# A change to a kernel

A Trainium2 kernel in Tile for eight cores. Each change is traced through the code before it is run; then its result is given, and at the end why.

## The inputs

From the reference program:

~~~python
D_MODEL = 1024
BATCH = 1
SEQ = 1024
DEPTH = 1
SSM_D_INNER = D_MODEL
SSM_HEAD_DIM = 64
SSM_HEADS = SSM_D_INNER // SSM_HEAD_DIM
SSM_GROUPS = 4
SSM_STATE = 128
SSM_CONV = 4
SSM_CHUNK = 128
SSM_CONV_DIM = SSM_D_INNER + 2 * SSM_GROUPS * SSM_STATE
ATT_D = D_MODEL
ATT_HEAD_DIM = 64
ATT_HEADS = ATT_D // ATT_HEAD_DIM
ATT_BLOCK = 128
RMS_EPS = 1e-6
IN_SPLITS = (SSM_D_INNER, SSM_CONV_DIM, SSM_HEADS, ATT_D, ATT_D, ATT_D, ATT_HEADS, ATT_D, D_MODEL, D_MODEL)
IN_COLS = SSM_D_INNER + SSM_CONV_DIM + SSM_HEADS + 4 * ATT_D + ATT_HEADS + 2 * D_MODEL
kernel_name = 'hybrid_ssd_fox_gated_merge'
_drawn_inputs = setup_float32
def setup_float32(seed: int = 0) -> dict:
    key = jax.random.key(0)
    ks = jax.random.split(key, 16)
    f32 = jnp.float32
    nl = DEPTH
    nrm = jax.random.normal
    x = nrm(ks[0], (BATCH, SEQ, D_MODEL), f32)
    pre_norm_g = 1.0 + 0.05 * nrm(ks[1], (nl, D_MODEL), f32)
    w_in = nrm(ks[2], (nl, D_MODEL, IN_COLS), f32) * D_MODEL ** -0.5
    conv_w = nrm(ks[3], (nl, SSM_CONV, SSM_CONV_DIM), f32) * SSM_CONV ** -0.5
    conv_b = 0.02 * nrm(ks[4], (nl, SSM_CONV_DIM), f32)
    dt0 = jnp.exp(jax.random.uniform(ks[5], (nl, SSM_HEADS), f32, minval=math.log(1e-3), maxval=math.log(1e-1)))
    dt_bias = dt0 + jnp.log(-jnp.expm1(-dt0))
    a_log = jnp.log(jax.random.uniform(ks[6], (nl, SSM_HEADS), f32, minval=1.0, maxval=16.0))
    d_skip = 1.0 + 0.1 * nrm(ks[7], (nl, SSM_HEADS), f32)
    ssm_norm_g = 1.0 + 0.05 * nrm(ks[8], (nl, SSM_D_INNER), f32)
    fgate_b = jax.random.uniform(ks[9], (nl, ATT_HEADS), f32, minval=1.0, maxval=4.0)
    w_branch_ssm = nrm(ks[10], (nl, SSM_D_INNER, D_MODEL), f32) * SSM_D_INNER ** -0.5
    w_branch_att = nrm(ks[11], (nl, ATT_D, D_MODEL), f32) * ATT_D ** -0.5
    w_out = nrm(ks[12], (nl, D_MODEL, D_MODEL), f32) * D_MODEL ** -0.5
    post_norm_g = 1.0 + 0.05 * nrm(ks[13], (nl, D_MODEL), f32)
    return {'x': x, 'pre_norm_g': pre_norm_g, 'w_in': w_in, 'conv_w': conv_w, 'conv_b': conv_b,
            'dt_bias': dt_bias, 'a_log': a_log, 'd_skip': d_skip, 'ssm_norm_g': ssm_norm_g,
            'fgate_b': fgate_b, 'w_branch_ssm': w_branch_ssm, 'w_branch_att': w_branch_att,
            'w_out': w_out, 'post_norm_g': post_norm_g}
def setup_float32(seed=0):
    import zlib
    import numpy as np
    out = dict(_drawn_inputs(seed))
    spreads = {}
    factors = {'conv_b': 2.977}
    for name, (base, spread) in spreads.items():
        noise = np.random.default_rng([zlib.crc32(name.encode()), seed]).standard_normal(out[name].shape)
        drawn = base * np.exp(spread * noise) if base else spread * noise
        out[name] = __import__('jax').numpy.asarray(drawn.astype(out[name].dtype))
    for name, factor in factors.items():
        out[name] = (out[name] * factor).astype(out[name].dtype)
    return out
def setup_inputs():
    return {k: jnp.asarray(v).astype(jnp.bfloat16) for k, v in setup_float32(0).items()}
~~~

## The kernel

This version passes the check below.

~~~python
import concourse.bass as bass
import concourse.tile as tile
from concourse import mybir
F32 = mybir.dt.float32
BF = mybir.dt.bfloat16
ACT = mybir.ActivationFunctionType
ALU = mybir.AluOpType
AX = mybir.AxisListType
T = 1024
KT = 8
EPS = 1e-6
O_Z, O_XS, O_B, O_C, O_DT = 0, 1024, 2048, 2560, 3072
O_Q, O_K, O_V, O_F, O_ZA, O_GS, O_GA = 3088, 4112, 5136, 6160, 6176, 7200, 8224
def input_shard_spec():
    c8 = ("core_a", "core_b", "hbm")
    return {
        "dt_bias": (None, c8),
        "a_log": (None, c8),
        "d_skip": (None, c8),
        "fgate_b": (None, c8),
    }
def kernel(tc: tile.TileContext, ins: dict, outs: list) -> None:
    nc = tc.nc
    x, w_in, out = ins["x"], ins["w_in"], outs[0]
    pid = nc.partition_id()
    grp = pid // 2
    groups = [list(range(8))]
    with (
        tc.sbuf_pool(name="sb", bufs=1) as sb,
        tc.psum_pool(name="ps", bufs=1) as ps,
    ):
        _n = [0]
        def S(shape, dt=BF, tag=None, bufs=1):
            _n[0] += 1
            return sb.tile(shape, dt, name=f"t{_n[0]}", tag=tag or f"t{_n[0]}", bufs=bufs)
        def P1(shape=(128, 512), dt=F32):
            _n[0] += 1
            return ps.tile(list(shape), dt, name=f"p{_n[0]}", tag="b1", bufs=2)
        def PM(shape=(128, 512), dt=F32):
            _n[0] += 1
            return ps.tile(list(shape), dt, name=f"p{_n[0]}", tag="mm", bufs=2)
        def P2(shape=(128, 1024), dt=F32):
            _n[0] += 1
            return ps.tile(list(shape), dt, name=f"p{_n[0]}", tag="b2", bufs=2)
        x2 = x[0]
        win = w_in[0]
        def load_cols(eng, off, n, idx, width=None, tag=None):
            t = S([128, KT, width or n], tag=tag)
            eng.dma_start(
                out=t[:, :, 0:n],
                in_=win[:, bass.ds(idx * n + off, n)].rearrange("(k p) c -> p k c", p=128),
            )
            return t
        xb = [S([128, 1024], BF, tag=f"pk{b}", bufs=2) for b in range(8)]
        for b in range(8):
            (nc.sync if b % 2 == 0 else nc.scalar).dma_start(out=xb[b][:], in_=x2[b * 128:(b + 1) * 128, :])
        ident = S([128, 128])
        nc.vector.memset(ident[:], 0.0)
        nc.gpsimd.affine_select(out=ident[:], in_=ident[:], compare_op=ALU.not_equal, fill=1.0, base=0, pattern=[[-1, 128]], channel_multiplier=1)
        pre_g = S([128, KT], F32)
        nc.gpsimd.dma_start(out=pre_g[:], in_=ins["pre_norm_g"][0].rearrange("(k p) -> p k", p=128))
        wv = load_cols(nc.sync, O_V, 128, pid, width=132)
        nc.gpsimd.dma_start(out=wv[:, :, 128:130], in_=win[:, bass.ds(pid * 2 + O_DT, 2)].rearrange("(k p) c -> p k c", p=128))
        nc.gpsimd.dma_start(out=wv[:, :, 130:132], in_=win[:, bass.ds(pid * 2 + O_F, 2)].rearrange("(k p) c -> p k c", p=128))
        hp = S([128, 6], F32)
        for i, nm_ in enumerate(("dt_bias", "fgate_b", "a_log")):
            nc.gpsimd.dma_start(out=hp[:, 2 * i:2 * i + 2], in_=ins[nm_][0:1, :].to_broadcast([128, 2]))
        w_q = load_cols(nc.sync, O_Q, 128, pid, tag="w_q")
        w_k = load_cols(nc.sync, O_K, 128, pid, tag="w_k")
        sm16 = S([128, 16])
        for i, (off, idx) in enumerate([(0, pid), (1024, grp), (1536, grp)]):
            nc.sync.dma_start(out=sm16[:, i * 4:i * 4 + 4], in_=ins["conv_w"][0][:, bass.ds(idx * 128 + off, 128)].rearrange("j c -> c j"))
            nc.sync.dma_start(out=sm16[:, 12 + i:13 + i], in_=ins["conv_b"][0][bass.ds(idx * 128 + off, 128)].unsqueeze(1))
        for h in range(2):
            nc.sync.dma_start(out=sm16[h * 64:(h + 1) * 64, 15:16], in_=ins["d_skip"][0:1, h:h + 1].to_broadcast([64, 1]))
        w_xs = load_cols(nc.sync, O_XS, 128, pid, tag="w_xs")
        w_B = load_cols(nc.sync, O_B, 128, grp, tag="w_B")
        w_C = load_cols(nc.sync, O_C, 128, grp, tag="w_C")
        w_z = load_cols(nc.sync, O_Z, 128, pid, tag="w_z")
        w_za = load_cols(nc.sync, O_ZA, 128, pid, tag="w_za")
        tri = S([128, 128])
        nc.vector.memset(tri[:], 0.0)
        nc.gpsimd.affine_select(out=tri[:], in_=tri[:], compare_op=ALU.is_gt, fill=1.0, base=0, pattern=[[-1, 128]], channel_multiplier=1)
        mask_qk = S([128, 128])
        nc.vector.memset(mask_qk[:], 0.0)
        nc.gpsimd.affine_select(out=mask_qk[:], in_=mask_qk[:], compare_op=ALU.is_ge, fill=-1e30, base=0, pattern=[[-1, 128]], channel_multiplier=1)
        mask_kq = S([128, 128])
        nc.vector.memset(mask_kq[:], 0.0)
        nc.gpsimd.affine_select(out=mask_kq[:], in_=mask_kq[:], compare_op=ALU.is_ge, fill=-1e30, base=0, pattern=[[1, 128]], channel_multiplier=-1)
        sng = S([128, KT], F32)
        nc.gpsimd.dma_start(out=sng[:], in_=ins["ssm_norm_g"][0].rearrange("(k p) -> p k", p=128))
        pg_b = S([128, 1024])
        nc.sync.dma_start(out=pg_b[:], in_=ins["post_norm_g"][0:1, :].to_broadcast([128, 1024]))
        w_g = S([128, KT, 2048])
        for k in range(0, KT, 2):
            nc.sync.dma_start(out=w_g[:, k:k + 2, :], in_=win[k * 128:(k + 2) * 128, O_GS:O_GS + 2048].rearrange("(k p) c -> p k c", p=128))
        w_bs = S([128, KT, 1024])
        w_ba = S([128, KT, 1024])
        for t, nm_ in ((w_bs, "w_branch_ssm"), (w_ba, "w_branch_att")):
            for k in range(0, KT, 4):
                nc.sync.dma_start(out=t[:, k:k + 4, :], in_=ins[nm_][0][k * 128:(k + 4) * 128, :].rearrange("(k p) c -> p k c", p=128))
        x_own = S([128, 1024])
        nc.sync.dma_start(out=x_own[:], in_=x2[bass.ds(pid * 128, 128), :])
        nhalf = S([128, 8], F32)
        nc.vector.memset(nhalf[:], -0.5)
        warm = S([128, 1], F32)
        nc.vector.memset(warm[:], 0.0)
        nc.scalar.activation(warm[:], warm[:], ACT.Exp)
        trif = S([128, 128], F32)
        nc.vector.tensor_copy(trif[:], tri[:])
        onesf = S([128, 128], F32)
        nc.vector.memset(onesf[:], 1.0)
        ones = S([128, 128])
        nc.vector.memset(ones[:], 1.0)
        vx = S([128, 8, 2, 65])
        nc.vector.memset(vx[:, :, :, 64], 1.0)
        lfp = S([128, 8, 2], F32)
        nc.vector.memset(lfp[:, 0, :], 0.0)
        QA = [S([128, T]) for _ in range(2)]
        KA = [S([128, T]) for _ in range(2)]
        for h in range(2):
            nc.vector.memset(QA[h][64:97, :], 0.0)
            nc.vector.memset(KA[h][64:97, :], 0.0)
            nc.vector.memset(QA[h][64:67, :], 1.0)
            nc.vector.memset(KA[h][96:97, :], 1.0)
        raws = [S([128, 3 + T]) for _ in range(3)]
        for r_ in raws:
            nc.vector.memset(r_[:, 0:3], 0.0)
        ys_r = S([128, 8, 128])
        ya_r = S([128, 8, 128])
        hT = S([128, KT, T], tag="hT")
        ssx = S([128, 8], F32)
        rsx = S([128, 8], F32)
        junk_a = S([128, 1024], tag="junk")
        junk_v = S([128, 1024], tag="yt")
        for b in range(8):
            if b % 2 == 0:
                nc.scalar.activation(junk_a[:], xb[b][:], ACT.Square, accum_out=ssx[:, b:b + 1])
            else:
                nc.vector.scalar_tensor_tensor(out=junk_v[:], in0=xb[b][:], scalar=1.0, in1=xb[b][:], op0=ALU.mult, op1=ALU.mult, accum_out=ssx[:, b:b + 1])
                sl = slice(b - 1, b + 1)
                nc.vector.tensor_scalar(out=rsx[:, sl], in0=ssx[:, sl], scalar1=1024.0 * EPS, scalar2=None, op0=ALU.add)
                nc.gpsimd.tensor_tensor(out=rsx[:, sl], in0=rsx[:, sl], in1=nhalf[:, 0:2], op=ALU.pow)
                for bb in (b - 1, b):
                    nc.vector.tensor_scalar(out=xb[bb][:], in0=xb[bb][:], scalar1=rsx[:, bb:bb + 1], scalar2=32.0, op0=ALU.mult, op1=ALU.mult)
        def transposes(half):
            for k in range(KT):
                pt = (P1 if k % 2 else PM)((128, 512), BF)
                for j in range(4):
                    nc.tensor.transpose(pt[:, j * 128:(j + 1) * 128], xb[half * 4 + j][:, k * 128:(k + 1) * 128], ident[:])
                dst = hT[:, k, half * 512:(half + 1) * 512]
                if k % 2 == 0:
                    nc.scalar.activation(dst, pt[:], ACT.Copy, scale=pre_g[:, k:k + 1])
                else:
                    nc.vector.tensor_scalar(out=dst, in0=pt[:], scalar1=pre_g[:, k:k + 1], scalar2=None, op0=ALU.mult)
        def proj(w, half):
            p = PM()
            for k in range(KT):
                nc.tensor.matmul(p[:], lhsT=w[:, k, :], rhs=hT[:, k, half * 512:(half + 1) * 512], start=(k == 0), stop=(k == KT - 1))
            return p
        u = S([128, 8, 4], F32)
        for half in range(2):
            transposes(half)
            for b in range(half * 4, half * 4 + 4):
                pv = PM()
                for k in range(KT):
                    nc.tensor.matmul(pv[:, 0:132], lhsT=hT[:, k, b * 128:(b + 1) * 128], rhs=wv[:, k, :], start=(k == 0), stop=(k == KT - 1))
                nc.vector.tensor_tensor(out=u[:, b, :], in0=pv[:, 128:132], in1=hp[:, 0:4], op=ALU.add)
                nc.scalar.copy(vx[:, b, :, 0:64], pv[:, 0:128].rearrange("p (h d) -> p h d", h=2))
            sl = slice(half * 512, (half + 1) * 512)
            p = proj(w_q, half)
            nc.scalar.activation(QA[0][0:64, sl], p[0:64, :], ACT.Copy, scale=0.125)
            nc.vector.tensor_scalar(out=QA[1][0:64, sl], in0=p[64:128, :], scalar1=0.125, scalar2=None, op0=ALU.mult)
            p = proj(w_k, half)
            nc.scalar.copy(KA[0][0:64, sl], p[0:64, :])
            nc.vector.tensor_copy(KA[1][0:64, sl], p[64:128, :])
        ua = S([128, 32], F32)
        uf = u[:].rearrange("p b c -> p (b c)")
        nc.scalar.activation(ua[:], uf, ACT.Abs)
        nc.scalar.activation(ua[:], ua[:], ACT.Exp, scale=-1.0)
        nc.scalar.activation(ua[:], ua[:], ACT.Ln, bias=1.0)
        aexp = S([128, 2], F32)
        nc.scalar.activation(aexp[:], hp[:, 4:6], ACT.Exp)
        ua3 = ua[:].rearrange("p (b c) -> p b c", c=4)
        dt = S([128, 8, 2], F32)
        lf = S([128, 8, 2], F32)
        nc.vector.scalar_tensor_tensor(out=lf[:], in0=u[:, :, 2:4], scalar=0.0, in1=ua3[:, :, 2:4], op0=ALU.min, op1=ALU.subtract)
        for b in range(1, 8):
            nc.vector.tensor_tensor(out=lfp[:, b, :], in0=lfp[:, b - 1, :], in1=lf[:, b - 1, :], op=ALU.add)
        nc.vector.scalar_tensor_tensor(out=dt[:], in0=u[:, :, 0:2], scalar=0.0, in1=ua3[:, :, 0:2], op0=ALU.max, op1=ALU.add)
        da = S([128, 8, 2], F32)
        for h in range(2):
            nc.vector.tensor_scalar(out=da[:, :, h], in0=dt[:, :, h], scalar1=aexp[:, h:h + 1], scalar2=-1.0, op0=ALU.mult, op1=ALU.mult)
        def split(src, n, parts):
            res, cur = [], src
            for i in range(parts):
                hi = S([128, n])
                nc.vector.tensor_copy(hi[:], cur)
                res.append(hi)
                if i + 1 < parts:
                    nxt = S([128, n], F32)
                    nc.vector.tensor_tensor(out=nxt[:], in0=cur, in1=hi[:], op=ALU.subtract)
                    cur = nxt[:]
            return res
        pf = P1()
        nc.tensor.matmul(pf[:, 0:16], lhsT=trif[:], rhs=lf[:].rearrange("p b h -> p (b h)"), start=True, stop=False)
        nc.tensor.matmul(pf[:, 0:16], lhsT=onesf[:], rhs=lfp[:].rearrange("p b h -> p (b h)"), start=False, stop=True)
        nf = S([128, 16], F32)
        nc.vector.tensor_scalar(out=nf[:], in0=pf[:, 0:16], scalar1=-1.0, scalar2=None, op0=ALU.mult)
        n3 = split(nf[:], 16, 3)
        nfs = S([128, 2, 8, 3])
        for i in range(3):
            nc.vector.tensor_copy(nfs[:, :, :, i], n3[i][:].rearrange("p (b h) -> p h b", h=2))
        for h in range(2):
            pr = P2()
            for b in range(8):
                nc.tensor.matmul(pr[64:67, b * 128:(b + 1) * 128], lhsT=nfs[:, h, b, :], rhs=ident[:], start=True, stop=True)
            nc.scalar.copy(KA[h][64:67, :], pr[64:67, :])
        sm = S([128, 16], F32)
        nc.vector.tensor_copy(sm[:], sm16[:])
        dg = S([128, 12, 128])
        for i in range(3):
            for j in range(4):
                nc.vector.tensor_scalar(out=dg[:, i * 4 + j, :], in0=ident[:], scalar1=sm[:, i * 4 + j:i * 4 + j + 1], scalar2=None, op0=ALU.mult)
        daf = da[:].rearrange("p b h -> p (b h)")
        dtf = dt[:].rearrange("p b h -> p (b h)")
        d2 = split(daf, 16, 2)
        pcs = P1()
        for i in range(2):
            nc.tensor.matmul(pcs[:, 0:16], lhsT=tri[:], rhs=d2[i][:], start=(i == 0), stop=(i == 1))
        cs = S([128, 16], F32)
        nc.vector.tensor_copy(cs[:], pcs[:, 0:16])
        seg = S([128, 2, T], F32, tag="seg")
        ecs = S([128, 2, T])
        te = S([128, 16], F32)
        dec = S([128, 16], F32)
        for h in range(2):
            for half in range(2):
                pb = P1()
                for c4 in range(4):
                    c = half * 4 + c4
                    for i in range(2):
                        nc.tensor.matmul(pb[:, c4 * 128:(c4 + 1) * 128], lhsT=d2[i][:, c * 2 + h:c * 2 + h + 1].to_broadcast([128, 128]), rhs=tri[:], start=(i == 0), stop=(i == 1))
                nc.scalar.activation(ecs[:, h, half * 512:(half + 1) * 512], pb[:], ACT.Exp)
                for c4 in range(4):
                    c = half * 4 + c4
                    j = c * 2 + h
                    nc.vector.tensor_scalar(out=seg[:, h, c * 128:(c + 1) * 128], in0=pb[:, c4 * 128:(c4 + 1) * 128], scalar1=cs[:, j:j + 1], scalar2=0.0, op0=ALU.subtract, op1=ALU.min)
                ends = pb[:].rearrange("p (c l) -> p c l", l=128)[:, :, 127]
                cs_v = cs[:].rearrange("p (c h) -> p h c", h=2)[:, h, half * 4:(half + 1) * 4]
                nc.vector.tensor_tensor(out=te[:].rearrange("p (c h) -> p h c", h=2)[:, h, half * 4:(half + 1) * 4], in0=ends, in1=cs_v, op=ALU.subtract)
                nc.vector.tensor_copy(dec[:].rearrange("p (c h) -> p h c", h=2)[:, h, half * 4:(half + 1) * 4], ends)
        nc.scalar.activation(te[:], te[:], ACT.Exp)
        nc.scalar.activation(dec[:], dec[:], ACT.Exp)
        decay = S([128, 2, T], tag="dcy")
        for h in range(2):
            nc.scalar.activation(decay[:, h, :], seg[:, h, :], ACT.Exp)
        w2 = S([128, 16], F32)
        nc.vector.tensor_tensor(out=w2[:], in0=te[:], in1=dtf, op=ALU.mult)
        szT = S([128, T])
        szaT = S([128, T])
        nm = [S([128, 8]) for _ in range(2)]
        def maxpass(h, qb):
            p = P2()
            w = (qb + 1) * 128
            for c0 in range(0, w, 512):
                c1 = min(w, c0 + 512)
                last = c1 == w
                nc.tensor.matmul(p[:, c0:c1], lhsT=QA[h][0:67, qb * 128:(qb + 1) * 128], rhs=KA[h][0:67, c0:c1], start=True, stop=not last)
                if last:
                    nc.tensor.matmul(p[:, qb * 128:w], lhsT=ident[:], rhs=mask_qk[:], start=False, stop=True)
            nc.vector.tensor_reduce(out=nm[h][:, qb:qb + 1], in_=p[:, 0:w], op=ALU.max, axis=AX.X, negate=True)
        conv = [S([128, T]) for _ in range(3)]
        for i, w in enumerate((w_xs, w_B, w_C)):
            for half in range(2):
                p = proj(w, half)
                nc.scalar.copy(raws[i][:, 3 + half * 512:3 + (half + 1) * 512], p[:])
                if i * 2 + half < 4:
                    maxpass(0, i * 4 + half * 2)
                    maxpass(0, i * 4 + half * 2 + 1)
            for half in range(2):
                pc = P1()
                for j in range(4):
                    nc.tensor.matmul(pc[:], lhsT=dg[:, i * 4 + j, :], rhs=raws[i][:, j + half * 512:j + half * 512 + 512], start=(j == 0), stop=(j == 3))
                nc.scalar.activation(conv[i][:, half * 512:(half + 1) * 512], pc[:], ACT.Silu, bias=sm[:, 12 + i:13 + i])
        xsT, BT, CT = conv
        def maxrow(h):
            pm = P2()
            for b in range(8):
                nc.tensor.matmul(pm[96:97, b * 128:(b + 1) * 128], lhsT=nm[h][:, b:b + 1], rhs=ident[:], start=True, stop=True)
            nc.vector.tensor_copy(QA[h][96:97, :], pm[96:97, :])
        ptx = P1((128, 1024), BF)
        for c in range(8):
            nc.tensor.transpose(ptx[:, c * 128:(c + 1) * 128], xsT[:, c * 128:(c + 1) * 128], ident[:])
        xdt = S([128, 16, 64], tag="w_xs")
        xde = S([128, 16, 64], tag="w_B")
        px3 = ptx[:].rearrange("p (c f) -> p c f", f=64)
        nc.vector.tensor_tensor(out=xde[:], in0=px3, in1=w2[:].unsqueeze(2).to_broadcast([128, 16, 64]), op=ALU.mult)
        nc.vector.tensor_tensor(out=xdt[:], in0=px3, in1=dtf.unsqueeze(2).to_broadcast([128, 16, 64]), op=ALU.mult)
        ptb = P1((128, 1024), BF)
        for c in range(8):
            nc.tensor.transpose(ptb[:, c * 128:(c + 1) * 128], BT[:, c * 128:(c + 1) * 128], ident[:])
        Bt = S([128, 1024], tag="w_C")
        nc.scalar.copy(Bt[:], ptb[:])
        G, CE = decay, ecs
        cbm = S([128, T], tag="w_q")
        for half in range(2):
            pcb = P1()
            for c4 in range(4):
                c = half * 4 + c4
                nc.tensor.matmul(pcb[:, c4 * 128:(c4 + 1) * 128], lhsT=BT[:, c * 128:(c + 1) * 128], rhs=CT[:, c * 128:(c + 1) * 128], start=True, stop=True)
            nc.vector.tensor_tensor(out=cbm[:, half * 512:(half + 1) * 512].rearrange("p (c l) -> p c l", l=128), in0=pcb[:].rearrange("p (c l) -> p c l", l=128), in1=tri[:].unsqueeze(1).to_broadcast([128, 4, 128]), op=ALU.mult)
        nc.gpsimd.tensor_tensor(out=CE[:, 1, :], in0=CT[:], in1=ecs[:, 1, :], op=ALU.mult)
        nc.vector.tensor_tensor(out=CE[:, 0, :], in0=CT[:], in1=ecs[:, 0, :], op=ALU.mult)
        psts = [P1(), P1()]
        for c in range(8):
            nc.tensor.matmul(psts[c // 4][:, (c % 4) * 128:(c % 4 + 1) * 128], lhsT=Bt[:, c * 128:(c + 1) * 128], rhs=xde[:, 2 * c:2 * c + 2, :].rearrange("p a b -> p (a b)"), start=True, stop=True)
        prevf = S([128, 8, 128], F32, tag="tg")
        prevb = S([128, 8, 128], tag="w_k")
        nc.vector.tensor_copy(prevf[:, 1, :], psts[0][:, 0:128])
        for c in range(2, 8):
            for h in range(2):
                hs = slice(h * 64, (h + 1) * 64)
                j = (c - 1) * 2 + h
                nc.vector.scalar_tensor_tensor(out=prevf[:, c, hs], in0=prevf[:, c - 1, hs], scalar=dec[:, j:j + 1], in1=psts[(c - 1) // 4][:, (c - 1) % 4 * 128 + h * 64:(c - 1) % 4 * 128 + (h + 1) * 64], op0=ALU.mult, op1=ALU.add)
        nc.vector.tensor_copy(prevb[:, 1:8, :], prevf[:, 1:8, :])
        for h in range(2):
            nc.vector.tensor_tensor(out=G[:, h, :], in0=cbm[:], in1=decay[:, h, :], op=ALU.mult)
        for w, o in ((w_z, szT), (w_za, szaT)):
            for half in range(2):
                p = proj(w, half)
                nc.scalar.activation(o[:, half * 512:(half + 1) * 512], p[:], ACT.Silu)
        yT = S([128, T], tag="w_z")
        for half in range(2):
            py = P1()
            for h in range(2):
                hs = slice(h * 64, (h + 1) * 64)
                for c4 in range(4):
                    c = half * 4 + c4
                    o = py[hs, c4 * 128:(c4 + 1) * 128]
                    nc.tensor.matmul(o, lhsT=xdt[:, 2 * c + h, :], rhs=G[:, h, c * 128:(c + 1) * 128], start=True, stop=(c == 0))
                    if c > 0:
                        nc.tensor.matmul(o, lhsT=prevb[:, c, hs], rhs=CE[:, h, c * 128:(c + 1) * 128], start=False, stop=True)
            sl = slice(half * 512, (half + 1) * 512)
            yt = S([128, 512], tag="yt")
            nc.vector.scalar_tensor_tensor(out=yt[:], in0=xsT[:, sl], scalar=sm[:, 15:16], in1=py[:], op0=ALU.mult, op1=ALU.add)
            nc.vector.tensor_tensor(out=yT[:, sl], in0=yt[:], in1=szT[:, sl], op=ALU.mult)
        with tc.collective(replica_groups=groups, shared_outs=[ys_r[:], ya_r[:]], sems=2) as cc:
            cc.remote_dma_broadcast_einops(ys_r[:], yT[:], remote_sem=cc.sems[0], rearrange="R p (S t) -> S p R t")
            cc.wait_inc(cc.sems[0], 16, acquire=[ys_r[:]])
            maxrow(0)
            for qb in range(8):
                maxpass(1, qb)
            maxrow(1)
            yaT = S([128, T], tag="w_za")
            oa = S([128, 8, 128])
            for h in range(2):
                Pk = []
                po = None
                for kb in range(9):
                    if kb < 8:
                        p = P2()
                        k0 = kb * 128
                        for c0 in range(0, T, 512):
                            a, c1 = max(k0, c0), c0 + 512
                            if a >= c1:
                                continue
                            first = a == k0
                            nc.tensor.matmul(p[:, a:c1], lhsT=KA[h][0:97, k0:k0 + 128], rhs=QA[h][0:97, a:c1], start=True, stop=not first)
                            if first:
                                nc.tensor.matmul(p[:, k0:k0 + 128], lhsT=ident[:], rhs=mask_kq[:], start=False, stop=True)
                        e = S([128, T], BF, tag=f"pk{kb}", bufs=2)
                        nc.scalar.activation(e[:, k0:T], p[:, k0:T], ACT.Exp)
                        Pk.append(e)
                    qb = kb - 1
                    if qb < 0:
                        continue
                    if qb % 4 == 0:
                        po = P1((128, 4, 65))
                    for j in range(qb + 1):
                        nc.tensor.matmul(po[:, qb % 4, :], lhsT=Pk[j][:, qb * 128:(qb + 1) * 128], rhs=vx[:, j, h, :], start=(j == 0), stop=(j == qb))
                    if qb % 4 == 3:
                        rec = S([128, 4], F32, tag="rec", bufs=2)
                        nc.vector.reciprocal(rec[:], po[:, :, 64])
                        nc.vector.tensor_tensor(out=oa[:, qb - 3:qb + 1, h * 64:(h + 1) * 64], in0=po[:, :, 0:64], in1=rec[:].unsqueeze(2).to_broadcast([128, 4, 64]), op=ALU.mult)
                        if h == 1:
                            sl = slice((qb - 3) * 128, (qb + 1) * 128)
                            pt = P1((128, 512), BF)
                            for j in range(4):
                                nc.tensor.transpose(pt[:, j * 128:(j + 1) * 128], oa[:, qb - 3 + j, :], ident[:])
                            nc.vector.tensor_tensor(out=yaT[:, sl], in0=pt[:], in1=szaT[:, sl], op=ALU.mult)
            cc.remote_dma_broadcast_einops(ya_r[:], yaT[:], remote_sem=cc.sems[1], rearrange="R p (S t) -> S p R t")
            cc.wait_inc(cc.sems[1], 16, acquire=[ya_r[:]])
            w_o = []
            for k in range(KT):
                w_o.append(S([128, 1024], BF, tag=f"pk{k}", bufs=2))
                nc.sync.dma_start(out=w_o[k][:], in_=ins["w_out"][0][k * 128:(k + 1) * 128, :])
            sq = S([128, 8, 128], tag="w_B")
            nc.vector.tensor_tensor(out=sq[:], in0=ys_r[:], in1=ys_r[:], op=ALU.mult)
            pss = PM()
            for g in range(4):
                for i in range(2):
                    nc.tensor.matmul(pss[:, g:g + 1], lhsT=sq[:, 2 * g + i, :], rhs=ones[:, 0:1], start=(i == 0), stop=(i == 1))
            rg4 = S([128, 4], F32)
            nc.vector.tensor_scalar(out=rg4[:], in0=pss[:, 0:4], scalar1=1.0 / 256, scalar2=EPS, op0=ALU.mult, op1=ALU.add)
            nc.gpsimd.tensor_tensor(out=rg4[:], in0=rg4[:], in1=nhalf[:, 0:4], op=ALU.pow)
            rdg = S([128, 4, 128], tag="yt")
            for g in range(4):
                nc.vector.tensor_scalar(out=rdg[:, g, :], in0=ident[:], scalar1=rg4[:, g:g + 1], scalar2=None, op0=ALU.mult)
            rg = PM()
            for g in range(4):
                nc.tensor.matmul(rg[:, g * 128:(g + 1) * 128], lhsT=ones[:], rhs=rdg[:, g, :], start=True, stop=True)
            yn = S([128, 8, 128], tag="w_C")
            for r in range(8):
                nc.vector.scalar_tensor_tensor(out=yn[:, r, :], in0=ys_r[:, r, :], scalar=sng[:, r:r + 1], in1=rg[:, (r // 2) * 128:(r // 2 + 1) * 128], op0=ALU.mult, op1=ALU.mult)
            hown = S([128, KT, 128], tag="w_xs")
            nc.vector.tensor_copy(hown[:], hT[:, :, bass.ds(pid * 128, 128)])
            tg = S([128, 16, 128], tag="tg")
            for q in range(4):
                p = PM()
                for j in range(4):
                    m = q * 4 + j
                    for k in range(KT):
                        nc.tensor.matmul(p[:, j * 128:(j + 1) * 128], lhsT=w_g[:, k, m * 128:(m + 1) * 128], rhs=hown[:, k, :], start=(k == 0), stop=(k == KT - 1))
                nc.scalar.activation(tg[:, q * 4:(q + 1) * 4, :], p[:].rearrange("p (a b) -> p a b", b=128), ACT.Tanh, scale=0.5)
        ms = S([128, 8, 128], tag="w_q")
        mT = S([128, 8, 128], tag="w_k")
        for bi, (wb, yr) in enumerate(((w_bs, yn), (w_ba, ya_r))):
            for half in range(2):
                p = PM()
                for j in range(4):
                    m = half * 4 + j
                    for k in range(KT):
                        nc.tensor.matmul(p[:, j * 128:(j + 1) * 128], lhsT=wb[:, k, m * 128:(m + 1) * 128], rhs=yr[:, k, :], start=(k == 0), stop=(k == KT - 1))
                sl = slice(half * 4, (half + 1) * 4)
                p3 = p[:].rearrange("p (a b) -> p a b", b=128)
                dst = ms if bi == 0 else mT
                nc.vector.scalar_tensor_tensor(out=dst[:, sl, :], in0=tg[:, bi * 8 + half * 4:bi * 8 + half * 4 + 4, :], scalar=1.0, in1=p3, op0=ALU.add, op1=ALU.mult)
                if bi == 1:
                    nc.vector.tensor_tensor(out=mT[:, sl, :], in0=mT[:, sl, :], in1=ms[:, sl, :], op=ALU.add)
        po2 = []
        ss2 = S([128, 2], F32)
        for half in range(2):
            p = P1()
            for k in range(KT):
                nc.tensor.matmul(p[:], lhsT=mT[:, k, :], rhs=w_o[k][:, half * 512:(half + 1) * 512], start=(k == 0), stop=(k == KT - 1))
            nc.scalar.activation(junk_a[:, half * 512:(half + 1) * 512], p[:], ACT.Square, accum_out=ss2[:, half:half + 1])
            po2.append(p)
        nc.vector.tensor_scalar(out=pg_b[:], in0=pg_b[:], scalar1=32.0, scalar2=None, op0=ALU.mult)
        rs = S([128, 1], F32)
        nc.vector.scalar_tensor_tensor(out=rs[:], in0=ss2[:, 0:1], scalar=4096.0 * EPS, in1=ss2[:, 1:2], op0=ALU.add, op1=ALU.add)
        nc.gpsimd.tensor_tensor(out=rs[:], in0=rs[:], in1=nhalf[:, 0:1], op=ALU.pow)
        of = S([128, 1024], tag="of")
        for half in range(2):
            sl = slice(half * 512, (half + 1) * 512)
            t = S([128, 512], BF, tag="rc")
            nc.vector.scalar_tensor_tensor(out=t[:], in0=po2[half][:], scalar=rs[:, 0:1], in1=pg_b[:, sl], op0=ALU.mult, op1=ALU.mult)
            nc.vector.tensor_tensor(out=of[:, sl], in0=t[:], in1=x_own[:, sl], op=ALU.add)
        o_r = S([128, 8, 1024], tag="hT")
        with tc.collective(replica_groups=groups, shared_outs=[o_r[:]], sems=1) as cc:
            cc.remote_dma_broadcast_einops(o_r[:], of[:], remote_sem=cc.sems[0], repeat="R p f -> S p R f")
            cc.wait_inc(cc.sems[0], 16, acquire=[o_r[:]])
        nc.sync.dma_start(out=out[0].rearrange("(r p) f -> p r f", p=128), in_=o_r[:])
~~~

## The check

Each version is built for the chip and then run in the instruction-level simulator with its race detector on. The run must end, and the outputs must be finite and agree with the reference within bounds. A version can fail by a data race, a semaphore race, a deadlock, NaN or inf, wrong values, a read of memory that it has not written, or a refusal by the build. The simulator fills memory that was never written with NaN and refuses most reads of bytes that still belong to an earlier tile. Tile gives a tile its slot at its first write; tiles of one tag take their slots in the order in which the code first writes them, while other ready work may be reordered; a deadlock over slots is found when the kernel is built.

## Change 1, to the kernel above

~~~diff
--- before.py
+++ after.py
@@ -1,6 +1,8 @@
 import concourse.bass as bass
 import concourse.tile as tile
 from concourse import mybir
+from concourse.libnrt import PhysicalAddress
+from concourse.replica_groups import get_dma_mask_from_physical, logical_to_physical_core_id
 F32 = mybir.dt.float32
 BF = mybir.dt.bfloat16
 ACT = mybir.ActivationFunctionType
@@ -84,23 +86,26 @@
         mask_qk = S([128, 128])
         nc.vector.memset(mask_qk[:], 0.0)
         nc.gpsimd.affine_select(out=mask_qk[:], in_=mask_qk[:], compare_op=ALU.is_ge, fill=-1e30, base=0, pattern=[[-1, 128]], channel_multiplier=1)
-        mask_kq = S([128, 128])
+        mask_kq = S([128, 256])
         nc.vector.memset(mask_kq[:], 0.0)
-        nc.gpsimd.affine_select(out=mask_kq[:], in_=mask_kq[:], compare_op=ALU.is_ge, fill=-1e30, base=0, pattern=[[1, 128]], channel_multiplier=-1)
+        nc.gpsimd.affine_select(out=mask_kq[:], in_=mask_kq[:], compare_op=ALU.is_ge, fill=-1e30, base=-128, pattern=[[1, 256]], channel_multiplier=-1)
         sng = S([128, KT], F32)
         nc.gpsimd.dma_start(out=sng[:], in_=ins["ssm_norm_g"][0].rearrange("(k p) -> p k", p=128))
-        pg_b = S([128, 1024])
-        nc.sync.dma_start(out=pg_b[:], in_=ins["post_norm_g"][0:1, :].to_broadcast([128, 1024]))
+        pg_b = S([128, 512])
+        for j in range(2):
+            nc.sync.dma_start(out=pg_b[j * 64:(j + 1) * 64, :], in_=ins["post_norm_g"][0:1, j * 512:(j + 1) * 512].to_broadcast([64, 512]))
         w_g = S([128, KT, 2048])
         for k in range(0, KT, 2):
             nc.sync.dma_start(out=w_g[:, k:k + 2, :], in_=win[k * 128:(k + 2) * 128, O_GS:O_GS + 2048].rearrange("(k p) c -> p k c", p=128))
-        w_bs = S([128, KT, 1024])
+        w_bs = S([128, KT, 1024], tag="w_bs")
         w_ba = S([128, KT, 1024])
         for t, nm_ in ((w_bs, "w_branch_ssm"), (w_ba, "w_branch_att")):
             for k in range(0, KT, 4):
                 nc.sync.dma_start(out=t[:, k:k + 4, :], in_=ins[nm_][0][k * 128:(k + 4) * 128, :].rearrange("(k p) c -> p k c", p=128))
-        x_own = S([128, 1024])
-        nc.sync.dma_start(out=x_own[:], in_=x2[bass.ds(pid * 128, 128), :])
+        x_own = [S([128, 512]) for _ in range(2)]
+        for c in range(2):
+            for j in range(2):
+                nc.sync.dma_start(out=x_own[c][j * 64:(j + 1) * 64, :], in_=x2[bass.ds(pid * 64 + c * 512, 64), j * 512:(j + 1) * 512])
         nhalf = S([128, 8], F32)
         nc.vector.memset(nhalf[:], -0.5)
         warm = S([128, 1], F32)
@@ -119,15 +124,12 @@
         QA = [S([128, T]) for _ in range(2)]
         KA = [S([128, T]) for _ in range(2)]
         for h in range(2):
-            nc.vector.memset(QA[h][64:97, :], 0.0)
-            nc.vector.memset(KA[h][64:97, :], 0.0)
-            nc.vector.memset(QA[h][64:67, :], 1.0)
-            nc.vector.memset(KA[h][96:97, :], 1.0)
+            nc.gpsimd.memset(QA[h][64:67, :], 1.0)
         raws = [S([128, 3 + T]) for _ in range(3)]
         for r_ in raws:
             nc.vector.memset(r_[:, 0:3], 0.0)
         ys_r = S([128, 8, 128])
-        ya_r = S([128, 8, 128])
+        ya_r = [S([128, 8, 64]) for _ in range(2)]
         hT = S([128, KT, T], tag="hT")
         ssx = S([128, 8], F32)
         rsx = S([128, 8], F32)
@@ -208,14 +210,15 @@
         nf = S([128, 16], F32)
         nc.vector.tensor_scalar(out=nf[:], in0=pf[:, 0:16], scalar1=-1.0, scalar2=None, op0=ALU.mult)
         n3 = split(nf[:], 16, 3)
-        nfs = S([128, 2, 8, 3])
+        nfs = S([128, 2, 8, 4])
+        nc.vector.memset(nfs[:, :, :, 3], 1.0)
         for i in range(3):
             nc.vector.tensor_copy(nfs[:, :, :, i], n3[i][:].rearrange("p (b h) -> p h b", h=2))
         for h in range(2):
             pr = P2()
             for b in range(8):
-                nc.tensor.matmul(pr[64:67, b * 128:(b + 1) * 128], lhsT=nfs[:, h, b, :], rhs=ident[:], start=True, stop=True)
-            nc.scalar.copy(KA[h][64:67, :], pr[64:67, :])
+                nc.tensor.matmul(pr[64:68, b * 128:(b + 1) * 128], lhsT=nfs[:, h, b, :], rhs=ident[:], start=True, stop=True)
+            nc.scalar.copy(KA[h][64:68, :], pr[64:68, :])
         sm = S([128, 16], F32)
         nc.vector.tensor_copy(sm[:], sm16[:])
         dg = S([128, 12, 128])
@@ -259,7 +262,9 @@
         nc.vector.tensor_tensor(out=w2[:], in0=te[:], in1=dtf, op=ALU.mult)
         szT = S([128, T])
         szaT = S([128, T])
-        nm = [S([128, 8]) for _ in range(2)]
+        nm = [S([128, 8, 4]) for _ in range(2)]
+        for h in range(2):
+            nc.vector.memset(nm[h][:, :, 0:3], 1.0)
         def maxpass(h, qb):
             p = P2()
             w = (qb + 1) * 128
@@ -269,7 +274,7 @@
                 nc.tensor.matmul(p[:, c0:c1], lhsT=QA[h][0:67, qb * 128:(qb + 1) * 128], rhs=KA[h][0:67, c0:c1], start=True, stop=not last)
                 if last:
                     nc.tensor.matmul(p[:, qb * 128:w], lhsT=ident[:], rhs=mask_qk[:], start=False, stop=True)
-            nc.vector.tensor_reduce(out=nm[h][:, qb:qb + 1], in_=p[:, 0:w], op=ALU.max, axis=AX.X, negate=True)
+            nc.vector.tensor_reduce(out=nm[h][:, qb, 3:4], in_=p[:, 0:w], op=ALU.max, axis=AX.X, negate=True)
         conv = [S([128, T]) for _ in range(3)]
         for i, w in enumerate((w_xs, w_B, w_C)):
             for half in range(2):
@@ -287,8 +292,8 @@
         def maxrow(h):
             pm = P2()
             for b in range(8):
-                nc.tensor.matmul(pm[96:97, b * 128:(b + 1) * 128], lhsT=nm[h][:, b:b + 1], rhs=ident[:], start=True, stop=True)
-            nc.vector.tensor_copy(QA[h][96:97, :], pm[96:97, :])
+                nc.tensor.matmul(pm[64:68, b * 128:(b + 1) * 128], lhsT=nm[h][:, b, :], rhs=ident[:], start=True, stop=True)
+            nc.vector.tensor_copy(QA[h][64:68, :], pm[64:68, :])
         ptx = P1((128, 1024), BF)
         for c in range(8):
             nc.tensor.transpose(ptx[:, c * 128:(c + 1) * 128], xsT[:, c * 128:(c + 1) * 128], ident[:])
@@ -330,7 +335,7 @@
             for half in range(2):
                 p = proj(w, half)
                 nc.scalar.activation(o[:, half * 512:(half + 1) * 512], p[:], ACT.Silu)
-        yT = S([128, T], tag="w_z")
+        yT = S([128, 8, 2, 64], tag="w_z")
         for half in range(2):
             py = P1()
             for h in range(2):
@@ -344,53 +349,69 @@
             sl = slice(half * 512, (half + 1) * 512)
             yt = S([128, 512], tag="yt")
             nc.vector.scalar_tensor_tensor(out=yt[:], in0=xsT[:, sl], scalar=sm[:, 15:16], in1=py[:], op0=ALU.mult, op1=ALU.add)
-            nc.vector.tensor_tensor(out=yT[:, sl], in0=yt[:], in1=szT[:, sl], op=ALU.mult)
-        with tc.collective(replica_groups=groups, shared_outs=[ys_r[:], ya_r[:]], sems=2) as cc:
-            cc.remote_dma_broadcast_einops(ys_r[:], yT[:], remote_sem=cc.sems[0], rearrange="R p (S t) -> S p R t")
+            nc.vector.tensor_tensor(out=yT[:, :, half, :], in0=yt[:].rearrange("p (s t) -> p s t", t=64), in1=szT[:, sl].rearrange("p (s t) -> p s t", t=64), op=ALU.mult)
+        with tc.collective(replica_groups=groups, shared_outs=[ys_r[:], ya_r[0][:], ya_r[1][:]], sems=3) as cc:
+            cc.remote_dma_broadcast_einops(ys_r[:], yT[:].rearrange("p s c t -> p (s c t)"), remote_sem=cc.sems[0], rearrange="R p (S t) -> S p R t")
             cc.wait_inc(cc.sems[0], 16, acquire=[ys_r[:]])
             maxrow(0)
             for qb in range(8):
                 maxpass(1, qb)
             maxrow(1)
-            yaT = S([128, T], tag="w_za")
             oa = S([128, 8, 128])
-            for h in range(2):
-                Pk = []
-                po = None
-                for kb in range(9):
-                    if kb < 8:
-                        p = P2()
-                        k0 = kb * 128
-                        for c0 in range(0, T, 512):
-                            a, c1 = max(k0, c0), c0 + 512
-                            if a >= c1:
-                                continue
-                            first = a == k0
-                            nc.tensor.matmul(p[:, a:c1], lhsT=KA[h][0:97, k0:k0 + 128], rhs=QA[h][0:97, a:c1], start=True, stop=not first)
-                            if first:
-                                nc.tensor.matmul(p[:, k0:k0 + 128], lhsT=ident[:], rhs=mask_kq[:], start=False, stop=True)
-                        e = S([128, T], BF, tag=f"pk{kb}", bufs=2)
-                        nc.scalar.activation(e[:, k0:T], p[:, k0:T], ACT.Exp)
-                        Pk.append(e)
-                    qb = kb - 1
-                    if qb < 0:
-                        continue
-                    if qb % 4 == 0:
-                        po = P1((128, 4, 65))
-                    for j in range(qb + 1):
-                        nc.tensor.matmul(po[:, qb % 4, :], lhsT=Pk[j][:, qb * 128:(qb + 1) * 128], rhs=vx[:, j, h, :], start=(j == 0), stop=(j == qb))
-                    if qb % 4 == 3:
-                        rec = S([128, 4], F32, tag="rec", bufs=2)
-                        nc.vector.reciprocal(rec[:], po[:, :, 64])
-                        nc.vector.tensor_tensor(out=oa[:, qb - 3:qb + 1, h * 64:(h + 1) * 64], in0=po[:, :, 0:64], in1=rec[:].unsqueeze(2).to_broadcast([128, 4, 64]), op=ALU.mult)
-                        if h == 1:
-                            sl = slice((qb - 3) * 128, (qb + 1) * 128)
-                            pt = P1((128, 512), BF)
-                            for j in range(4):
-                                nc.tensor.transpose(pt[:, j * 128:(j + 1) * 128], oa[:, qb - 3 + j, :], ident[:])
-                            nc.vector.tensor_tensor(out=yaT[:, sl], in0=pt[:], in1=szaT[:, sl], op=ALU.mult)
-            cc.remote_dma_broadcast_einops(ya_r[:], yaT[:], remote_sem=cc.sems[1], rearrange="R p (S t) -> S p R t")
-            cc.wait_inc(cc.sems[1], 16, acquire=[ya_r[:]])
+            yaT = [S([128, 512], tag=f"ya{c}") for c in range(2)]
+            Pk = {}
+            def scores(c, h, pr):
+                p = P2()
+                e0 = max(0, pr * 256 - c * 512)
+                for i in range(2):
+                    kb = 2 * pr + i
+                    nc.tensor.matmul(p[:, i * 512 + e0:(i + 1) * 512], lhsT=KA[h][0:68, kb * 128:(kb + 1) * 128], rhs=QA[h][0:68, c * 512 + e0:(c + 1) * 512], start=True, stop=(kb < 4 * c))
+                    if kb >= 4 * c:
+                        d = i * 512 + e0
+                        nc.tensor.matmul(p[:, d:d + 128 * (i + 1)], lhsT=ident[:], rhs=mask_kq[:, 128 * (1 - i):], start=False, stop=True)
+                tag = pr + 2 * h if c == 0 else (pr + 4 * (1 - h))
+                e = S([128, 1024], BF, tag=f"pk{tag}", bufs=2)
+                nc.scalar.activation(e[:].rearrange("p (i q) -> p i q", i=2)[:, :, e0:], p[:].rearrange("p (i q) -> p i q", i=2)[:, :, e0:], ACT.Exp)
+                Pk[c, h, pr] = e
+            pos = {}
+            def pv(c, h, qbs):
+                if (c, h) not in pos:
+                    pos[c, h] = P1((128, 4, 65))
+                po = pos[c, h]
+                for qb in qbs:
+                    for kb in range(qb + 1):
+                        o = (kb % 2) * 512 + (qb - 4 * c) * 128
+                        nc.tensor.matmul(po[:, qb % 4, :], lhsT=Pk[c, h, kb // 2][:, o:o + 128], rhs=vx[:, kb, h, :], start=(kb == 0), stop=(kb == qb))
+                if qbs[-1] % 4 < 3:
+                    return
+                rec = S([128, 4], F32, tag="rec", bufs=2)
+                nc.vector.reciprocal(rec[:], po[:, :, 64])
+                nc.vector.tensor_tensor(out=oa[:, 4 * c:4 * c + 4, h * 64:(h + 1) * 64], in0=po[:, :, 0:64], in1=rec[:].unsqueeze(2).to_broadcast([128, 4, 64]), op=ALU.mult)
+                if h == 1:
+                    pt = P1((128, 512), BF)
+                    for j in range(4):
+                        nc.tensor.transpose(pt[:, j * 128:(j + 1) * 128], oa[:, 4 * c + j, :], ident[:])
+                    nc.vector.tensor_tensor(out=yaT[c][:], in0=pt[:], in1=szaT[:, c * 512:(c + 1) * 512], op=ALU.mult)
+                    cc.remote_dma_broadcast_einops(ya_r[c][:], yaT[c][:], remote_sem=cc.sems[1 + c], rearrange="R p (S t) -> S p R t")
+                    cc.wait_inc(cc.sems[1 + c], 16, acquire=[ya_r[c][:]])
+            work = []
+            for c in range(2):
+                for h in range(2):
+                    for pr in range(2 * c + 2):
+                        work.append((scores, (c, h, pr)))
+                        if pr >= 2 * c:
+                            work.append((pv, (c, h, [2 * pr, 2 * pr + 1])))
+            late = []
+            for fn, args in work:
+                if fn is scores:
+                    fn(*args)
+                    for a in late:
+                        pv(*a)
+                    late = []
+                else:
+                    late.append(args)
+            for a in late:
+                pv(*a)
             w_o = []
             for k in range(KT):
                 w_o.append(S([128, 1024], BF, tag=f"pk{k}", bufs=2))
@@ -414,7 +435,8 @@
             for r in range(8):
                 nc.vector.scalar_tensor_tensor(out=yn[:, r, :], in0=ys_r[:, r, :], scalar=sng[:, r:r + 1], in1=rg[:, (r // 2) * 128:(r // 2 + 1) * 128], op0=ALU.mult, op1=ALU.mult)
             hown = S([128, KT, 128], tag="w_xs")
-            nc.vector.tensor_copy(hown[:], hT[:, :, bass.ds(pid * 128, 128)])
+            for c in range(2):
+                nc.vector.tensor_copy(hown[:, :, c * 64:(c + 1) * 64], hT[:, :, bass.ds(pid * 64 + c * 512, 64)])
             tg = S([128, 16, 128], tag="tg")
             for q in range(4):
                 p = PM()
@@ -423,41 +445,59 @@
                     for k in range(KT):
                         nc.tensor.matmul(p[:, j * 128:(j + 1) * 128], lhsT=w_g[:, k, m * 128:(m + 1) * 128], rhs=hown[:, k, :], start=(k == 0), stop=(k == KT - 1))
                 nc.scalar.activation(tg[:, q * 4:(q + 1) * 4, :], p[:].rearrange("p (a b) -> p a b", b=128), ACT.Tanh, scale=0.5)
-        ms = S([128, 8, 128], tag="w_q")
-        mT = S([128, 8, 128], tag="w_k")
-        for bi, (wb, yr) in enumerate(((w_bs, yn), (w_ba, ya_r))):
+            ms = S([128, 8, 128], tag="w_q")
             for half in range(2):
                 p = PM()
                 for j in range(4):
                     m = half * 4 + j
                     for k in range(KT):
-                        nc.tensor.matmul(p[:, j * 128:(j + 1) * 128], lhsT=wb[:, k, m * 128:(m + 1) * 128], rhs=yr[:, k, :], start=(k == 0), stop=(k == KT - 1))
+                        nc.tensor.matmul(p[:, j * 128:(j + 1) * 128], lhsT=w_bs[:, k, m * 128:(m + 1) * 128], rhs=yn[:, k, :], start=(k == 0), stop=(k == KT - 1))
                 sl = slice(half * 4, (half + 1) * 4)
-                p3 = p[:].rearrange("p (a b) -> p a b", b=128)
-                dst = ms if bi == 0 else mT
-                nc.vector.scalar_tensor_tensor(out=dst[:, sl, :], in0=tg[:, bi * 8 + half * 4:bi * 8 + half * 4 + 4, :], scalar=1.0, in1=p3, op0=ALU.add, op1=ALU.mult)
-                if bi == 1:
-                    nc.vector.tensor_tensor(out=mT[:, sl, :], in0=mT[:, sl, :], in1=ms[:, sl, :], op=ALU.add)
-        po2 = []
-        ss2 = S([128, 2], F32)
-        for half in range(2):
-            p = P1()
+                nc.vector.scalar_tensor_tensor(out=ms[:, sl, :], in0=tg[:, sl, :], scalar=1.0, in1=p[:].rearrange("p (a b) -> p a b", b=128), op0=ALU.add, op1=ALU.mult)
+            nc.vector.tensor_scalar(out=pg_b[:], in0=pg_b[:], scalar1=32.0, scalar2=None, op0=ALU.mult)
+        of = [S([128, 512], tag=f"of{c}") for c in range(2)]
+        def finish(c):
+            mT = S([128, 8, 64], tag=f"mT{c}")
+            ts = slice(c * 64, (c + 1) * 64)
+            for half in range(2):
+                p = PM((128, 4, 64))
+                for j in range(4):
+                    m = half * 4 + j
+                    for k in range(KT):
+                        nc.tensor.matmul(p[:, j, :], lhsT=w_ba[:, k, m * 128:(m + 1) * 128], rhs=ya_r[c][:, k, :], start=(k == 0), stop=(k == KT - 1))
+                sl = slice(half * 4, (half + 1) * 4)
+                nc.vector.scalar_tensor_tensor(out=mT[:, sl, :], in0=tg[:, 8 + half * 4:12 + half * 4, ts], scalar=1.0, in1=p[:], op0=ALU.add, op1=ALU.mult)
+                nc.vector.tensor_tensor(out=mT[:, sl, :], in0=mT[:, sl, :], in1=ms[:, sl, ts], op=ALU.add)
+            po = P1()
             for k in range(KT):
-                nc.tensor.matmul(p[:], lhsT=mT[:, k, :], rhs=w_o[k][:, half * 512:(half + 1) * 512], start=(k == 0), stop=(k == KT - 1))
-            nc.scalar.activation(junk_a[:, half * 512:(half + 1) * 512], p[:], ACT.Square, accum_out=ss2[:, half:half + 1])
-            po2.append(p)
-        nc.vector.tensor_scalar(out=pg_b[:], in0=pg_b[:], scalar1=32.0, scalar2=None, op0=ALU.mult)
-        rs = S([128, 1], F32)
-        nc.vector.scalar_tensor_tensor(out=rs[:], in0=ss2[:, 0:1], scalar=4096.0 * EPS, in1=ss2[:, 1:2], op0=ALU.add, op1=ALU.add)
-        nc.gpsimd.tensor_tensor(out=rs[:], in0=rs[:], in1=nhalf[:, 0:1], op=ALU.pow)
-        of = S([128, 1024], tag="of")
-        for half in range(2):
-            sl = slice(half * 512, (half + 1) * 512)
+                for j in range(2):
+                    nc.tensor.matmul(po[j * 64:(j + 1) * 64, :], lhsT=mT[:, k, :], rhs=w_o[k][:, j * 512:(j + 1) * 512], start=(k == 0), stop=(k == KT - 1))
+            ss = S([128, 2], F32)
+            rs = S([128, 1], F32)
+            nc.scalar.activation(junk_a[:, 0:512], po[:], ACT.Square, accum_out=ss[:, 0:1])
+            for j in range(2):
+                nc.vector.tensor_copy(ss[j * 64:(j + 1) * 64, 1:2], ss[(1 - j) * 64:(2 - j) * 64, 0:1])
+            nc.vector.scalar_tensor_tensor(out=rs[:], in0=ss[:, 0:1], scalar=4096.0 * EPS, in1=ss[:, 1:2], op0=ALU.add, op1=ALU.add)
+            nc.gpsimd.tensor_tensor(out=rs[:], in0=rs[:], in1=nhalf[:, 0:1], op=ALU.pow)
             t = S([128, 512], BF, tag="rc")
-            nc.vector.scalar_tensor_tensor(out=t[:], in0=po2[half][:], scalar=rs[:, 0:1], in1=pg_b[:, sl], op0=ALU.mult, op1=ALU.mult)
-            nc.vector.tensor_tensor(out=of[:, sl], in0=t[:], in1=x_own[:, sl], op=ALU.add)
-        o_r = S([128, 8, 1024], tag="hT")
-        with tc.collective(replica_groups=groups, shared_outs=[o_r[:]], sems=1) as cc:
-            cc.remote_dma_broadcast_einops(o_r[:], of[:], remote_sem=cc.sems[0], repeat="R p f -> S p R f")
-            cc.wait_inc(cc.sems[0], 16, acquire=[o_r[:]])
-        nc.sync.dma_start(out=out[0].rearrange("(r p) f -> p r f", p=128), in_=o_r[:])
+            nc.vector.scalar_tensor_tensor(out=t[:], in0=po[:], scalar=rs[:, 0:1], in1=pg_b[:], op0=ALU.mult, op1=ALU.mult)
+            nc.vector.tensor_tensor(out=of[c][:], in0=t[:], in1=x_own[c][:], op=ALU.add)
+        o_r = [S([128, 8, 512], tag=tag) for tag in ("hT", "w_bs")]
+        with tc.collective(replica_groups=groups, shared_outs=[o_r[0][:], o_r[1][:]], sems=2) as cc:
+            for c in range(2):
+                finish(c)
+                o2 = out[0][c * 512:(c + 1) * 512, :].rearrange("(r t) f -> t r f", t=64)
+                for arm in tc.SwitchCoreId([mybir.EngineType.Pool, mybir.EngineType.SP]):
+                    rank = arm.logical % 8
+                    phys = logical_to_physical_core_id(arm.logical - rank, arm.node_id_4)
+                    dst = PhysicalAddress.from_phys(phys, node_id=arm.node_id_4)
+                    mask = get_dma_mask_from_physical(arm.pa.phys, phys)
+                    cc.remote_dma(o_r[c][:, rank, :], of[c][:], remote_sem=cc.sems[c], pid=dst.pnc, routing_id=dst.rid, dma_engine_mask=mask)
+                    if rank == 0:
+                        arrivals = sum(
+                            bin(get_dma_mask_from_physical(logical_to_physical_core_id(arm.logical + r, arm.node_id_4), phys)).count("1")
+                            for r in range(8)
+                        )
+                        cc.wait_inc(cc.sems[c], arrivals, acquire=[o_r[c][:]])
+                        for j in range(2):
+                            nc.sync.dma_start(out=o2[:, :, j * 512:(j + 1) * 512], in_=o_r[c][j * 64:(j + 1) * 64, :, :])
~~~

### Trace

**1. Hunks, in order.**
- Imports: `PhysicalAddress`, `get_dma_mask_from_physical`, `logical_to_physical_core_id`.
- `mask_kq` becomes 256 wide with base -128.
- `pg_b` becomes [128, 512], column half j on partitions 64j.. .
- `w_bs` gets a tag. `x_own` becomes two tiles of 64 tokens by two column halves.
- QA/KA memsets shrink to rows 64:67 of QA, on GpSimd. `ya_r` becomes two [128, 8, 64] tiles.
- `nfs` gains a fourth column of ones; `KA` rows 64:68 come from it.
- `nm` becomes [128, 8, 4]; `maxrow` writes QA rows 64:68.
- `yT` becomes [128, 8, 2, 64]; the first collective has three outputs and three semaphores.
- Attention is redone by query half c, head h and key pair pr, with tags `pk*`, `ya0`, `ya1`.
- `hown` gathers two 64-token pieces; `ms` and the `pg_b` scaling move earlier.
- `finish(c)` replaces the tail. `o_r` is two tiles in tags `hT` and `w_bs`. Only rank 0 collects and stores.

**2. Mask.** `base=-128, pattern=[[1, 256]], channel_multiplier=-1` keeps 0 where q - 128 - p >= 0. Columns 0..127 are all -1e30; columns 128..255 are causal. For i=0, `mask_kq[:, 128:]` is 128 wide and goes to `d:d+128`. For i=1 the whole 256 goes to `d:d+256`: the first query block is all masked, the next is causal. With kb = 2pr+1 and first query block 2pr, that is right. Width 128(i+1) matches both times.

**3. Augmented rows.** Does any K=68 matmul read an unwritten row? KA 0:64 comes from the projection; 64:68 from `nc.scalar.copy(KA[h][64:68, :], pr[64:68, :])`, giving three splits and a row of ones. QA 64:67 is 1.0 by memset; `maxpass` reads only 0:67. `maxrow` then writes 64:68 from `nm[h][:, b, :]`, columns 1, 1, 1, -max. Row 67 therefore gives 1 × (-max). The memset of columns 0:3 and the reduce into `nm[h][:, qb, 3:4]` for all eight qb cover `nm`. Every row is written before its first read, so dropping the memsets of rows 67..96 costs nothing.

**4. Score loops.** c=0, h=0, pr=0: e0=0; kb 0 writes p[0:512], kb 1 writes p[512:1024], one bank each, both masked. c=0, pr=1: e0=256; writes 256:512 and 768:1024, d=256 and 768; for i=1 the mask reaches 1024, within the bank. c=1, pr=0: e0=max(0,-512)=0, kb < 4, no mask, stop=True. c=1, pr=3: e0=256, kb 6 and 7. The Exp reads exactly `[:, :, e0:]`, all written.

**5. Does pv read an unwritten part of `e`?** It reads offset (qb-4c)·128 within half kb%2. Since kb <= qb, qb >= 2(kb//2), so that offset is at least e0. For qb=6, kb=6: offset 256 = e0. For kb=7, qb=7: 512+384, past the masked block. Closed by that inequality.

**6. Order of the late list.** scores(0,0,0); scores(0,0,1); pv(0,0,[0,1]); scores(0,1,0); pv(0,0,[2,3]); scores(0,1,1); pv(0,1,[0,1]); scores(1,0,0); pv(0,1,[2,3]), which transposes and broadcasts c=0. The last is pv(1,1,[6,7]). Every `Pk[c, h, kb // 2]` key exists by then: pv(1,0,[4,5]) follows scores(1,0,3) and needs only pr 0..2. The earlier Python variable `pv` is rebound after its last use.

**7. Slots of pk.** Each tag has two. xb takes the first. c=0 takes pk0,1 (h=0) and pk2,3 (h=1) as second. c=1, h=0 takes pk4..7 as second. c=1, h=1 takes pk0..3 as third, over xb, whose last reads are the early transposes. `w_o` takes pk0..3 as fourth, over the c=0 tiles read by c=0 pv, and pk4..7 as third, over xb. No tile waits on a reader that waits on it.

**8. PSUM.** b1 two banks, mm two, b2 four: still eight. One `po` at a time plus `pt` fits b1. The four 65-column groups in `po` run one after the other, so a later start clears bits of finished groups only.

**9. `finish` accumulation.** `po[j * 64:(j + 1) * 64, :]` interleaves two groups in one bank: start j=0, start j=1, then k=1.. . Would the second start clear the first's bits? The Trainium skill's PSUM page says the zero region is bank × written quadrants, and groups in different quadrants of one bank are independent. j=0 covers quadrants 0,1; j=1 covers 2,3. The operands keep the full 128 rows, so no different row tiles arise. It closes.

**10. Norm.** `ss[:, 0:1]` holds half-row sums; the two copies swap 64-partition halves into column 1. One input each, so no pair of inputs in different quadrants. The sum is the full row; eps 4096 and the factor 32 are unchanged, and `pg_b` is scaled once before either finish. `x_own[c]` and `pg_b` carry half j on partitions 64j.., as `po` does.

**11. Token mapping.** `yT[:, :, half, :]` takes token half·512 + s·64 + t; flattened (s c t), rank s gets 128 columns in order (c, t). `hown` copies hT at pid·64 + c·512 into c·64. `ms[:, sl, ts]`, `tg[..., ts]` and `ya_r[c]` agree on the same 64 tokens. `o2` has token c·512 + r·64 + t, as `o_r[c][:, rank, :]`.

**12. Space.** New bytes per partition: ya0, ya1 2 KiB; mT0, mT1 2 KiB; mask 256; `nm`, `nfs` about 128; minus 1 KiB for `pg_b`. The total comes to: pk 32 KiB, w_g 32, w_bs and w_ba 32, hT 16, seven projection tags 14, seg 8, raws and conv 12, QA/KA 8, ecs and decay 8, tg 4, and about 36 for the rest, near 202 KiB. The Trainium skill gives about 208 KiB usable. The two o_r tiles are 8 KiB each in 16 KiB slots.

**13. Final gather.** Could a remote write land while rank 0 reads hT or w_bs? hT's last reader is `hown`, w_bs's the `ms` matmuls, both before the collective that names both tiles in `shared_outs`. Each c has its own semaphore, and `arrivals` sums the popcounts of the same mask function over (sender, rank 0), the self send included. Each sender uses `get_dma_mask_from_physical(arm.pa.phys, phys)`, so the counts agree if the increment is one per engine. The DMA page describes the increment as counting engines; the internals of `remote_dma` are not printed.

**14. Does rank 0's wait for c=0 block itself?** Its own send precedes `cc.wait_inc` in the arm. Other cores' c=0 sends need only `ya_r[0]`, already delivered by the first collective. finish(1) follows, and nobody's c=0 send needs it. The two stores read `o_r[c]` after the acquire.

**15. Output.** Ranks 1..7 never store `out`. The code shows a full output on rank 0 only: 2 × 2 stores of [64, 8, 512] cover all 1024 rows. Which core's output is compared is not printed. Output from rank 0 alone is finite and complete.

**16. Weighing.** No certain fault was found. The riskiest new access is the remote write to `o_r[c]` with its counted wait, closed by matching masks and a separate semaphore per c. What remains open is the unprinted builder behaviour and which core's output is read. The forecast is a pass.

Verdict before the run: it passes the check (chance of passing: 75 in 100).

### Result

The version passed the check.

## Why change 1 passed

A near version read memory that it had not written, or went out of bounds:

~~~text
concourse.bass_interp.WorkerFailure: Worker process crashed during simulation: 1 (exit code 1), 2 (exit code 1), 3 (exit code 1), 4 (exit code 1), 5 (exit code 1), 6 (exit code 1), 7 (exit code 1), 8 (exit code 1)
Worker 1 raised RuntimeError: Attempt to read data for psum tensor p177_1005 (id: 80) accessed memory that's potentially conflicting with
- p169_975 (line 46, id: 76)
- p171_985 (line 46, id: 78)
~~~

From that version to this one:

~~~diff
--- before.py
+++ after.py
@@ -87,7 +87,7 @@
         nc.vector.memset(mask_qk[:], 0.0)
         nc.gpsimd.affine_select(out=mask_qk[:], in_=mask_qk[:], compare_op=ALU.is_ge, fill=-1e30, base=0, pattern=[[-1, 128]], channel_multiplier=1)
-        mask_kq = S([128, 128])
+        mask_kq = S([128, 256])
         nc.vector.memset(mask_kq[:], 0.0)
-        nc.gpsimd.affine_select(out=mask_kq[:], in_=mask_kq[:], compare_op=ALU.is_ge, fill=-1e30, base=0, pattern=[[1, 128]], channel_multiplier=-1)
+        nc.gpsimd.affine_select(out=mask_kq[:], in_=mask_kq[:], compare_op=ALU.is_ge, fill=-1e30, base=-128, pattern=[[1, 256]], channel_multiplier=-1)
         sng = S([128, KT], F32)
         nc.gpsimd.dma_start(out=sng[:], in_=ins["ssm_norm_g"][0].rearrange("(k p) -> p k", p=128))
@@ -368,9 +368,9 @@
                     nc.tensor.matmul(p[:, i * 512 + e0:(i + 1) * 512], lhsT=KA[h][0:68, kb * 128:(kb + 1) * 128], rhs=QA[h][0:68, c * 512 + e0:(c + 1) * 512], start=True, stop=(kb < 4 * c))
                     if kb >= 4 * c:
-                        d = i * 512 + kb * 128 - c * 512
-                        nc.tensor.matmul(p[:, d:d + 128], lhsT=ident[:], rhs=mask_kq[:], start=False, stop=True)
+                        d = i * 512 + e0
+                        nc.tensor.matmul(p[:, d:d + 128 * (i + 1)], lhsT=ident[:], rhs=mask_kq[:, 128 * (1 - i):], start=False, stop=True)
                 tag = pr + 2 * h if c == 0 else (pr + 4 * (1 - h))
                 e = S([128, 1024], BF, tag=f"pk{tag}", bufs=2)
-                nc.scalar.activation(e[:, e0:], p[:, e0:], ACT.Exp)
+                nc.scalar.activation(e[:].rearrange("p (i q) -> p i q", i=2)[:, :, e0:], p[:].rearrange("p (i q) -> p i q", i=2)[:, :, e0:], ACT.Exp)
                 Pk[c, h, pr] = e
             pos = {}
~~~

It could most easily have broken in `scores`, at the Exp over a trimmed key pair. For pr = 1 with c = 0, `e0` is 256. The two score matmuls start at `i * 512 + e0`, so they fill columns 256–511 and 768–1023 of `p`; columns 512–767 are never written.

The passing line views `p` as `"p (i q) -> p i q"` and takes `[:, :, e0:]`, which is exactly the written columns. Each mask matmul also stays inside them: 256–383 for i = 0, 768–1023 for i = 1.

The near version ran `nc.scalar.activation(e[:, e0:], p[:, e0:], ACT.Exp)`, one run over columns 256–1023 that takes in the 256 unwritten ones. Its message is that read: `p177_1005` met bytes of `p169_975` and `p171_985`.

The message does not name the line of the read. Counting the tiles through `_n` makes `p177` the scores tile of (0, 0, 1), `p171` the `maxrow(1)` tile, which wrote only rows 64–67, and `p169` the `maxpass(1, 6)` tile, which wrote columns 0–895. Two-slot alternation puts all three in one slot.

The deciding rule, no reading of an earlier tile's bytes, comes from the stated check and the message.

On a chip. No chip run of this version is shown, and a pass in the simulator leaves that open.

The trace in hindsight. The forecast was right. Step 4 decided it: its trip for pr = 1 lists "256:512 and 768:1024" and finds that the Exp reads exactly `[:, :, e0:]`. Step 5 closes the matching reads of `e`.

Step 14 is false in "need only `ya_r[0]`". `finish(0)` also reads `ms[:, sl, ts]`, which comes from `ys_r` through `yn`, as well as `tg`, `w_o[k]`, `pg_b` and `x_own[0]`. Nor does the first collective make `ya_r[0]` "already delivered": the matmuls in `finish(0)` that read it wait for its count. Its question of a wait blocking itself also falls away: `cc.wait_inc` here holds no engine, and the stores that read `o_r[c]` wait.

Steps 13 and 15 rested on unprinted parts: the increments of `remote_dma`, and which core's output is compared. The pass settles both for the simulator only.

To carry over. When two causally trimmed score blocks share one PSUM tile, compare the columns each matmul writes with the range the following activation reads: a contiguous slice from the first offset also covers the unwritten head of the second block.
